# A change to a kernel

A Trainium2 kernel in raw Bass. Each change is traced through the code before it is run; then its result is given, and at the end why.

## The inputs

From the reference program:

~~~python
D_MODEL = 2048
BATCH = 1
SEQ = 256
DEPTH = 1
BRANCH_WIDTH = 1024
N_BRANCHES = 3
BLOCK_Q = 128
NORM_EPS = 1e-6
DA_HEADS = 8
DA_HEAD_DIM = 64
DA_V_DIM = 2 * DA_HEAD_DIM
ML_HEADS = 4
ML_QK_DIM = 128
ML_V_DIM = 256
ML_CONV = 4
ML_CHUNK = 64
ML_QK_WIDTH = 2 * ML_HEADS * ML_QK_DIM
DSA_HEADS = 8
DSA_LATENT = 256
DSA_V_DIM = 128
IDX_HEADS = 16
IDX_DIM = 64
IDX_TOPK_MAX = 256
IN_SPLITS = (
    DA_HEADS * 2 * DA_HEAD_DIM,
    DA_HEADS * 2 * DA_HEAD_DIM,
    DA_HEADS * DA_V_DIM,
    BRANCH_WIDTH,
    ML_QK_WIDTH,
    ML_HEADS * ML_V_DIM,
    2 * ML_HEADS,
    BRANCH_WIDTH,
    BRANCH_WIDTH,
    DSA_HEADS * DSA_LATENT,
    DSA_LATENT,
    IDX_HEADS * IDX_DIM,
    IDX_DIM,
    IDX_HEADS,
    BRANCH_WIDTH,
    N_BRANCHES * D_MODEL,
)
N_IN = sum(IN_SPLITS)
kernel_name = "hybrid_diffattn_mlstm_dsa_gated"
_drawn_inputs = setup_inputs
def setup_inputs(seed: int = 0) -> dict:
    key = jax.random.key(seed)
    ks = jax.random.split(key, 16)
    nrm = jax.random.normal
    f32 = jnp.float32
    x = nrm(ks[0], (BATCH, SEQ, D_MODEL), f32)
    pre_norm_g = 1.0 + 0.02 * nrm(ks[1], (DEPTH, D_MODEL), f32)
    w_in = nrm(ks[2], (DEPTH, D_MODEL, N_IN), f32) * (D_MODEL ** -0.5)
    da_lambda = 0.1 * nrm(ks[3], (DEPTH, 4, DA_HEAD_DIM), f32)
    da_norm_g = 1.0 + 0.02 * nrm(ks[4], (DEPTH, DA_V_DIM), f32)
    ml_conv_w = nrm(ks[5], (DEPTH, ML_CONV, ML_QK_WIDTH), f32) * (ML_CONV ** -0.5)
    ml_conv_b = 0.02 * nrm(ks[6], (DEPTH, ML_QK_WIDTH), f32)
    base = jnp.stack([jnp.zeros((ML_HEADS,), f32), jnp.linspace(3.0, 6.0, ML_HEADS, dtype=f32)])
    ml_gate_b = base[None] + 0.1 * nrm(ks[7], (DEPTH, 2, ML_HEADS), f32)
    ml_norm_g = 1.0 + 0.02 * nrm(ks[8], (DEPTH, ML_V_DIM), f32)
    dsa_kv_norm_g = 1.0 + 0.02 * nrm(ks[9], (DEPTH, DSA_LATENT), f32)
    dsa_ik_norm_g = 1.0 + 0.02 * nrm(ks[10], (DEPTH, IDX_DIM), f32)
    dsa_w_uv = nrm(ks[11], (DEPTH, DSA_HEADS, DSA_LATENT, DSA_V_DIM), f32) * (DSA_LATENT ** -0.5)
    w_branch = nrm(ks[12], (DEPTH, N_BRANCHES, BRANCH_WIDTH, D_MODEL), f32) * (BRANCH_WIDTH ** -0.5)
    w_out = nrm(ks[13], (DEPTH, D_MODEL, D_MODEL), f32) * (D_MODEL ** -0.5)
    post_norm_g = 1.0 + 0.02 * nrm(ks[14], (DEPTH, D_MODEL), f32)
    return {"x": x, "pre_norm_g": pre_norm_g, "w_in": w_in, "da_lambda": da_lambda,
            "da_norm_g": da_norm_g, "ml_conv_w": ml_conv_w, "ml_conv_b": ml_conv_b,
            "ml_gate_b": ml_gate_b, "ml_norm_g": ml_norm_g, "dsa_kv_norm_g": dsa_kv_norm_g,
            "dsa_ik_norm_g": dsa_ik_norm_g, "dsa_w_uv": dsa_w_uv, "w_branch": w_branch,
            "w_out": w_out, "post_norm_g": post_norm_g}
def setup_inputs(seed=0):
    import zlib
    import numpy as np
    out = dict(_drawn_inputs(seed))
    spreads = {}
    factors = {'da_lambda': 8.0,
     'da_norm_g': 4.81,
     'ml_conv_b': 8.0,
     'ml_norm_g': 7.666,
     'dsa_kv_norm_g': 8.0,
     'dsa_ik_norm_g': 3.815,
     'post_norm_g': 3.942}
    for name, (base, spread) in spreads.items():
        noise = np.random.default_rng([zlib.crc32(name.encode()), seed]).standard_normal(out[name].shape)
        drawn = base * np.exp(spread * noise) if base else spread * noise
        out[name] = __import__('jax').numpy.asarray(drawn.astype(out[name].dtype))
    for name, factor in factors.items():
        out[name] = (out[name] * factor).astype(out[name].dtype)
    return out
~~~

## The kernel

This version passes the check below. Parts that the changes do not touch are left out, as marked.

~~~python
import math
from contextlib import ExitStack
import concourse.bass as bass
from concourse import mybir
F32 = mybir.dt.float32
F32R = mybir.dt.float32r
ALU = mybir.AluOpType
ACT = mybir.ActivationFunctionType
AX = mybir.AxisListType
P = 128
D_MODEL = 2048
SEQ = 256
TILES = SEQ // P
KT = D_MODEL // P
WIDTH = 1024
YT = WIDTH // P
BRANCHES = 3
EPS = 1e-6
LAM_INIT = 0.8 - 0.6 * math.exp(0.0)
DA_HEADS, DA_DIM, DA_V = 8, 64, 128
ML_HEADS, ML_QK, ML_V, ML_CONV = 4, 128, 256, 4
DSA_HEADS, DSA_LATENT, DSA_V = 8, 256, 128
IDX_HEADS, IDX_DIM, TOPK = 16, 64, SEQ // 4
COL_A = 0
COL_ML_QKV = 4096
COL_ML_IF = 6144
COL_ML_OZ = 6152
COL_DSA_Q = 8200
COL_DSA_KV = 10248
COL_IQ = 10504
COL_IK = 11528
COL_DSA_Z = 11608
COL_GATES = 12632
KV0, IK0, IW0, IF0, SMALL = 0, 256, 320, 336, 344
X_LOADS = 4
GROUP = 512
UNIT_KT = 2
RING = 4
AHEAD = 4
FULL_UNITS = KT // UNIT_KT
HALF_UNITS = YT // UNIT_KT
IDX_TURNS = 2
MASKED = -1e38
TAKEN = -3e38
class Part:
    def __init__(self, unit0, group0, turns, units, groups):
        self.unit0, self.group0, self.turns, self.units, self.groups = unit0, group0, turns, units, groups
    def unit(self, i, k):
        return i * self.units + (self.unit0 + k)
    def group(self, i, k):
        return i * self.groups + (self.group0 + k)
    def next(self, turns, units, groups):
        return Part(self.unit0 + self.turns * self.units, self.group0 + self.turns * self.groups,
                    turns, units, groups)
EARLY_UNITS = {6: (0,), 7: (1, 2, 3)}
PS = Part(0, 0, 1, FULL_UNITS, 1)
PA = PS.next(4, 2 * FULL_UNITS, 2)
PB = PA.next(4, 2 * FULL_UNITS, 2)
PC = PB.next(4, 2 * FULL_UNITS, 2)
PAIR_UNITS = FULL_UNITS + HALF_UNITS
PP = [PC.next(4, PAIR_UNITS, 2)]
PP.append(PP[0].next(4, PAIR_UNITS, 2))
PP.append(PP[1].next(4, PAIR_UNITS, 2))
PO = PP[2].next(1, 4 * FULL_UNITS, 4)
ALL_UNITS = PO.unit0 + PO.units
def landed_count(part, i, k):
    use = (part.unit0 + k) // RING
    if part is PS and use < 2:
        return 48 * (use + 1)
    return i * (16 * part.units // RING) + (16 * (use - 2) + 96 + 16)
def split_span(part, k):
    n = k + AHEAD
    return SMALL if part is PS and n < FULL_UNITS else GROUP
class Steps:
    def __init__(self, engine, sem):
        self.engine, self.sem, self.base, self.k, self.per, self.i = engine, sem, 0, 0, 0, 0
    def enter(self, i, per):
        self.base, self.i, self.per, self.k = self.base + self.k, i, per, 0
    def leave(self, turns):
        assert self.k == self.per, (self.k, self.per)
        self.base, self.k, self.per, self.i = self.base + turns * self.per, 0, 0, 0
    def step(self, instruction):
        self.k += 1
        instruction.then_inc(self.sem, 1)
        self.engine.wait_ge(self.sem, self.i * self.per + (self.base + self.k))
def build(nc, x, pre_norm_g, w_in, da_lambda, da_norm_g, ml_conv_w, ml_conv_b, ml_gate_b, ml_norm_g,
          dsa_kv_norm_g, dsa_ik_norm_g, dsa_w_uv, w_branch, w_out, post_norm_g, out):
    with ExitStack() as ctx:
        def sb(name, shape, dt=F32):
            return ctx.enter_context(nc.sbuf_tensor(name, shape, dt))
        def sem(name):
            return ctx.enter_context(nc.semaphore(name))
        xhi = sb("xhi", [P, KT, SEQ], F32R)
        xlo = sb("xlo", [P, KT, SEQ], F32R)
# ... lines 95 to 97 left out
        area0 = sb("area0", [P, TILES, 4096])
# ... lines 99 to 101 left out
        mixed = sb("mixed", [P, TILES, D_MODEL])
# ... lines 103 to 109 left out
        cols = sb("cols", [P, 56])
# ... lines 111 to 116 left out
        tiny = sb("tiny", [P, 168])
# ... lines 118 to 128 left out
        sso, rstdo = tiny[:, 68:76].rearrange("p (t g) -> p t g", t=TILES), tiny[:, 76:78]
# ... lines 130 to 134 left out
        forget_t = tiny[:, 156:164].rearrange("p (t h) -> p t h", t=TILES)
        conv_h = tiny[:, 132:142].rearrange("p (a j) -> p a j", a=2)
        wait_carrier = tiny[:, 166:167]
        one = tiny[:, 142:143]
        spare = [tiny[:, 143 + n:144 + n] for n in range(10)]
        def view(base, at, *shape):
            n = 1
            for s in shape:
                n *= s
            flat = base[:, at:at + n]
            if len(shape) == 2:
                return flat.rearrange("p (a b) -> p a b", a=shape[0])
            if len(shape) == 3:
                return flat.rearrange("p (a b c) -> p a b c", a=shape[0], b=shape[1])
            return flat
        early = mixed[:, :, :].rearrange("p t n -> p (t n)")
        x_sb = mixed
        turned = area0[:, :, :].rearrange("p t n -> p (t n)")[:, 0:KT * SEQ].rearrange("p (k s) -> p k s", k=KT)
        da_q, da_k, da_v = (view(early, 256 * n, TILES, P) for n in range(3))
        da_qkT = view(early, 768, 2, SEQ)
        da_s = view(early, 1280, 2, 3 * P)
# ... lines 156 to 194 left out
        out_sb = area0[:, :, 0:D_MODEL]
        x_again = area0[:, :, D_MODEL:2 * D_MODEL]
        post_g = area1[:, 0, D_MODEL:2 * D_MODEL]
        stream = [[ctx.enter_context(nc.psum_tensor(f"stream{g}{t}", [P, GROUP], F32)) for t in range(TILES)]
                  for g in range(2)]
        M = [ctx.enter_context(nc.psum_tensor(f"mixer{n}", [P, GROUP], F32)) for n in range(4)]
        banks = [stream[0][0], stream[0][1], stream[1][0], stream[1][1], *M]
        merge_banks = M + stream[PP[2].group0 % 2] + M[0:2]
        def out_pair(g):
            return (PO.group0 + 1 + g) % 2
        x_landed = [sem(f"x_landed{n}") for n in range(X_LOADS)]
        rows_landed = sem("rows_landed")
        consts_landed = sem("consts_landed")
        raw_landed = [sem(f"raw_landed{n}") for n in range(RING)]
        uv_landed = sem("uv_landed")
        end_landed = sem("end_landed")
        stored = sem("stored")
        whi_ready = sem("whi_ready")
        wlo_ready = sem("wlo_ready")
        units_done = sem("units_done")
        banks_free = sem("banks_free")
        masks_ready = sem("masks_ready")
        dve_step, act_step, pool_step = sem("dve_step"), sem("act_step"), sem("pool_step")
        ssx_ready, msx_ready, stdx_ready = sem("ssx_ready"), sem("msx_ready"), sem("stdx_ready")
        cols_turned, cols_ready = sem("cols_turned"), sem("cols_ready")
        rstdx_ready, x_turned, h_ready = sem("rstdx_ready"), sem("x_turned"), sem("h_ready")
        xhi_ready, xlo_ready = sem("xhi_ready"), sem("xlo_ready")
        lam_sum_ready, lam_exp_ready = sem("lam_sum_ready"), sem("lam_exp_ready")
        kv_ms_ready, kv_std_ready, kv_normed = sem("kv_ms_ready"), sem("kv_std_ready"), sem("kv_normed")
# ... lines 224 to 240 left out
        gate_tanh, prod_ready, mixed_added, iw_fetched = (sem("gate_tanh"), sem("prod_ready"), sem("mixed_added"),
                                                          sem("iw_fetched"))
# ... lines 243 to 247 left out
                                                          sem("dsa_ob_ready"))
        dsa_out, dsa_y, dsa_tz = sem("dsa_out"), sem("dsa_y"), sem("dsa_tz")
        merged_psum, merged_hi, merged_lo = sem("merged_psum"), sem("merged_hi"), sem("merged_lo")
        out_copied = sem("out_copied")
        out_ss, out_ms, out_std, y_scaled, y_final = (sem("out_ss"), sem("out_ms"), sem("out_std"), sem("y_scaled"),
                                                     sem("y_final"))
        ROW_OUT = D_MODEL // GROUP
        x_d = x[0].rearrange("(t p) d -> p t d", p=P)
        out_d = out[0].rearrange("(t p) d -> p t d", p=P)
# ... lines 257 to 261 left out
        def _(sp):
            def load_group(units, part, i, k0, source, col, ahead=False, waited=False):
                for u in range(units):
                    k = k0 + u
                    slot = (part.unit0 + k) % RING
                    if not (waited and u == 0):
                        sp.wait_ge(wlo_ready, part.unit(i, k) - RING + 1 + (ahead and u == units - 1))
                    sp.dma_start(raw[:, slot, :, :],
                                 source[:, UNIT_KT * u:UNIT_KT * (u + 1), bass.ds(col, GROUP)]
                                 ).then_inc(raw_landed[slot], 16)
            def load_small(u):
                slot = u % RING
                if u >= RING:
                    sp.wait_ge(wlo_ready, u - RING + 1)
                for at, col, n in ((KV0, COL_DSA_KV, DSA_LATENT), (IK0, COL_IK, IDX_DIM + IDX_HEADS),
                                   (IF0, COL_ML_IF, 2 * ML_HEADS)):
                    sp.dma_start(raw[:, slot, :, at:at + n],
                                 w_in_d[:, UNIT_KT * u:UNIT_KT * (u + 1), col:col + n]
                                 ).then_inc(raw_landed[slot], 16)
# ... lines 281 to 312 left out
            for b in range(BRANCHES):
                if b == 1:
                    sp.wait_ge(yb_ready, ML_HEADS * TILES)
                    sp.dma_start(w_uv, dsa_w_uv[0].rearrange("h (c p) v -> p h c v", p=P)).then_inc(uv_landed, 16)
                with sp.Fori(0, PP[b].turns) as i:
                    load_group(FULL_UNITS, PP[b], i, 0, w_in_d, i * GROUP + (COL_GATES + b * D_MODEL), ahead=True)
                    load_group(HALF_UNITS, PP[b], i, FULL_UNITS, w_branch_d[b], i * GROUP, waited=True)
            sp.wait_ge(y_psum, 8)
            for t in range(TILES):
                sp.dma_start(x_again[:, t, :], x_d[:, t, :]).then_inc(end_landed, 16)
            sp.dma_start(post_g, post_norm_g[0].partition_broadcast(P)).then_inc(end_landed, 16)
            for g in range(ROW_OUT):
                load_group(FULL_UNITS, PO, 0, g * FULL_UNITS, w_out_d, g * GROUP)
            for n in range(TILES * ROW_OUT):
                t, g = n // ROW_OUT, n % ROW_OUT
                sp.wait_ge(y_final, n + 1)
                sp.dma_start(out_d[:, t, g * GROUP:(g + 1) * GROUP],
                             out_sb[:, t, g * GROUP:(g + 1) * GROUP]).then_inc(stored, 16)
            sp.wait_ge(stored, 16 * TILES * ROW_OUT)
        @block.gpsimd
        def _(pool):
            steps = Steps(pool, pool_step)
# ... lines 335 to 346 left out
            nc.gpsimd.affine_select(out=selrow[:, :, :], in_=selrow[:, :, :], compare_op=ALU.not_equal, fill=1.0,
                                    base=0, pattern=[[-1, ML_HEADS], [0, P]], channel_multiplier=1
                                    ).then_inc(masks_ready, 1)
            for b in range(8):
                pool.wait_ge(xhi_ready, b + 1)
                nc.gpsimd.tensor_tensor(xlo[:, 2 * b:2 * b + 2, :], turned[:, 2 * b:2 * b + 2, :],
                                        xhi[:, 2 * b:2 * b + 2, :].bitcast(F32), ALU.subtract).then_inc(xlo_ready, 1)
            pool.wait_ge(banks_free, 4 + 2 * PB.group0)
            pool.wait_ge(consts_landed, 6 * 16)
            def fetch_da(head, parts):
                for n in parts:
                    nc.gpsimd.tensor_copy((da_q, da_k, da_v)[n], area0[:, :, bass.ds(head * P + n * WIDTH, P)]
                                          ).then_inc(da_v_fetched if n == 2 else da_fetched, 1)
            for n, to in enumerate((da_q, da_k)):
                nc.gpsimd.tensor_copy(to, area0[:, :, n * WIDTH:n * WIDTH + P]).then_inc(da_fetched, 1)
            with pool.Fori(0, PB.turns) as i:
                for s in range(2):
# ... lines 364 to 400 left out
            with pool.Fori(0, IDX_TURNS) as i:
                for s in range(4):
                    pool.wait_ge(units_done, PP[0].unit(i, 3 * s))
                    nc.gpsimd.tensor_copy(iq_sb, area0[:, :, bass.ds(i * 512 + (2048 + P * s), P)]
                                          ).then_inc(idx_fetched, 1)
                    pool.wait_ge(idx_added, i * 16 + (4 * s + 1))
                    nc.gpsimd.tensor_copy(iw_pair, small[:, :, bass.ds(i * 8 + (IW0 + 2 * s), 2)]
                                          ).then_inc(iw_fetched, 1)
            with pool.Fori(0, PP[1].turns) as i:
                for s in range(2):
                    h = i * 2 + s
                    pool.wait_ge(units_done, PP[1].unit(i, 6 * s))
                    nc.gpsimd.tensor_copy(dsa_q, area0[:, :, bass.ds(h * DSA_LATENT, DSA_LATENT)]
                                          ).then_inc(dsa_fetched, 1)
            pool.wait_ge(end_landed, 48)
            for n in range(TILES * ROW_OUT):
                t, g = n // ROW_OUT, n % ROW_OUT
                pool.wait_ge(y_scaled, n + 1)
                to = out_sb[:, t, g * GROUP:(g + 1) * GROUP]
                nc.gpsimd.tensor_tensor(to, to, x_again[:, t, g * GROUP:(g + 1) * GROUP], ALU.add).then_inc(y_final, 1)
        @block.scalar
        def _(act):
            def round_unit(part, i, k):
                n = k + AHEAD
                slot = (part.unit0 + n) % RING
                width = SMALL if part is PS and n < FULL_UNITS else GROUP
                act.wait_ge(raw_landed[slot], landed_count(part, i, n))
                if part.unit0 + n >= RING:
                    act.wait_ge(units_done, part.unit(i, n) - RING + 1)
                nc.scalar.activation(whi[:, slot, :, 0:width], raw[:, slot, :, 0:width], ACT.Copy
                                     ).then_inc(whi_ready, 1)
            def take_group(part, i, k_end, bank_pair, to, width=GROUP):
                act.wait_ge(units_done, part.unit(i, k_end))
                for t in range(TILES):
                    nc.scalar.activation(to[t], stream[bank_pair][t][:, 0:width], ACT.Copy, scale=rstdx[:, t:t + 1]
                                         ).then_inc(banks_free, 1)
            act.wait_ge(cols_turned, 1)
            nc.scalar.activation(cols[:, :], M[0][:, 0:56], ACT.Copy).then_inc(cols_ready, 1)
            for b in range(8):
                act.wait_ge(h_ready, 2 * b + 2)
                nc.scalar.activation(xhi[:, 2 * b:2 * b + 2, :], turned[:, 2 * b:2 * b + 2, :], ACT.Copy
                                     ).then_inc(xhi_ready, 1)
                for u in EARLY_UNITS.get(b, ()):
                    round_unit(PS, 0, u - AHEAD)
            for t in range(TILES):
                nc.scalar.activation(area1[:, t, 0:D_MODEL], x_sb[:, t, :], ACT.Square,
                                     accum_out=ssx[:, t:t + 1]).then_inc(ssx_ready, 1)
            act.wait_ge(msx_ready, 1)
            nc.scalar.activation(rstdx, rstdx, ACT.Sqrt).then_inc(stdx_ready, 1)
            for u in range(FULL_UNITS):
                round_unit(PS, 0, u)
            act.wait_ge(rstdx_ready, 2)
            take_group(PS, 0, FULL_UNITS, 0, [small[:, t, :] for t in range(TILES)], SMALL)
            act.wait_ge(lam_sum_ready, 2)
# ... lines 455 to 538 left out
            def gates(part, i, n0):
                act.wait_ge(units_done, part.unit(i, FULL_UNITS))
                act.wait_ge(prod_ready, i * 2 + (2 * n0 + 2))
                for t in range(TILES):
                    nc.scalar.activation(sig[:, t, :], stream[part.group0 % 2][t][:, :], ACT.Tanh,
                                         scale=half_rstdx[:, t:t + 1]).then_inc(gate_tanh, 1)
# ... lines 545 to 566 left out
            def turn_y(n):
                for b in range(4):
                    act.wait_ge(y_psum, 4 * n + b + 1)
                    nc.scalar.activation(yhi[:, 2 * b:2 * b + 2, :], M[b][:, :].rearrange("p (k s) -> p k s", k=2),
                                         ACT.Copy).then_inc(yhi_ready, 1)
            act.wait_ge(units_done, PP[1].unit0)
            turn_y(0)
            with act.Fori(0, PP[1].turns) as i:
                for v in range(PAIR_UNITS):
# ... lines 576 to 598 left out
                    if v == FULL_UNITS - 1:
                        gates(PP[1], i, 4)
            act.wait_ge(units_done, PP[2].unit0)
            turn_y(1)
            with act.Fori(0, PP[2].turns) as i:
                for v in range(PAIR_UNITS):
                    round_unit(PP[2], i, v)
                    if v == FULL_UNITS - 1:
                        gates(PP[2], i, 8)
            for b in range(8):
                act.wait_ge(merged_psum, b + 1)
                nc.scalar.activation(xhi[:, 2 * b:2 * b + 2, :], merge_banks[b][:, :].rearrange("p (k s) -> p k s", k=2),
                                     ACT.Copy).then_inc(merged_hi, 1)
            for g in range(ROW_OUT):
                for u in range(FULL_UNITS):
                    if PO.unit0 + g * FULL_UNITS + u + AHEAD < ALL_UNITS:
                        round_unit(PO, 0, g * FULL_UNITS + u)
                act.wait_ge(units_done, PO.unit0 + (g + 1) * FULL_UNITS)
                pair = stream[out_pair(g)]
                for t in range(TILES):
                    nc.scalar.activation(mixed[:, t, 0:GROUP], pair[t][:, :], ACT.Square,
                                         accum_out=sso[:, t, g:g + 1]).then_inc(out_ss, 1)
                    nc.scalar.activation(out_sb[:, t, g * GROUP:(g + 1) * GROUP], pair[t][:, :], ACT.Copy
                                         ).then_inc(out_copied, 1)
            act.wait_ge(out_ms, 1)
            nc.scalar.activation(rstdo, rstdo, ACT.Sqrt).then_inc(out_std, 1)
        @block.vector
        def _(dve):
            steps = Steps(dve, dve_step)
            def split_unit(part, i, k):
                n = k + AHEAD
                slot = (part.unit0 + n) % RING
                width = SMALL if part is PS and n < FULL_UNITS else GROUP
                dve.wait_ge(whi_ready, part.unit(i, n) + 1)
                nc.vector.tensor_tensor(wlo[:, slot, :, 0:width], raw[:, slot, :, 0:width],
                                        whi[:, slot, :, 0:width].bitcast(F32), ALU.subtract).then_inc(wlo_ready, 1)
            nc.vector.memset(spare[0], 0.0).then_inc(banks_free, 4)
            nc.vector.memset(spare[1], 0.0).then_inc(da_o_out, 1)
# ... lines 637 to 639 left out
            nc.vector.memset(spare[6], 0.0).then_inc(dsa_y, 1)
            nc.vector.memset(spare[7], 0.0).then_inc(gate_tanh, 2)
            nc.vector.memset(spare[8], 0.0).then_inc(prod_ready, 2)
            steps.step(nc.vector.memset(one, 1.0))
            dve.wait_ge(cols_ready, 1)
            for b in range(8):
                dve.wait_ge(x_turned, b + 1)
                for k in range(2 * b, 2 * b + 2):
                    nc.vector.tensor_scalar(turned[:, k, :], banks[b][:, (k % 2) * SEQ:(k % 2 + 1) * SEQ],
                                            cols[:, 40 + k:41 + k], None, ALU.mult).then_inc(h_ready, 1)
                for u in EARLY_UNITS.get(b, ()):
                    split_unit(PS, 0, u - AHEAD)
            dve.wait_ge(ssx_ready, 2)
            nc.vector.tensor_scalar(rstdx, ssx, 1.0 / D_MODEL, EPS, ALU.mult, ALU.add).then_inc(msx_ready, 1)
            dve.wait_ge(stdx_ready, 1)
            nc.vector.reciprocal(rstdx, rstdx).then_inc(rstdx_ready, 1)
            dve.wait_ge(rstdx_ready, 1)
            nc.vector.tensor_scalar(half_rstdx, rstdx, 0.5, None, ALU.mult).then_inc(rstdx_ready, 1)
            for u in range(FULL_UNITS):
                split_unit(PS, 0, u)
# ... lines 660 to 836 left out
            def gate_branch(part, i, n0):
                dve.wait_ge(units_done, part.unit(i, PAIR_UNITS))
                dve.wait_ge(gate_tanh, i * 2 + (2 * n0 + 4))
                for t in range(TILES):
                    columns = mixed[:, t, bass.ds(i * GROUP, GROUP)]
                    nc.vector.scalar_tensor_tensor(prod[:, t, :] if n0 else columns, sig[:, t, :], 1.0,
                                                   stream[(part.group0 + 1) % 2][t][:, :], ALU.add, ALU.mult
                                                   ).then_inc(prod_ready, 1)
                if n0:
                    for t in range(TILES):
                        dve.wait_ge(prod_ready, i * 2 + (2 * n0 + t + 3))
                        columns = mixed[:, t, bass.ds(i * GROUP, GROUP)]
                        nc.vector.tensor_tensor(columns, columns, prod[:, t, :], ALU.add).then_inc(mixed_added, 1)
# ... lines 850 to 867 left out
            def carry_wait():
                nc.vector.tensor_copy(wait_carrier, causal[:, 0:1])
# ... lines 870 to 886 left out
            def turn_y(n):
                for b in range(4):
                    dve.wait_ge(yhi_ready, 4 + 4 * n + b + 1)
                    nc.vector.tensor_tensor(ylo[:, 2 * b:2 * b + 2, :], M[b][:, :].rearrange("p (k s) -> p k s", k=2),
                                            yhi[:, 2 * b:2 * b + 2, :].bitcast(F32), ALU.subtract
                                            ).then_inc(ylo_ready, 1)
# ... lines 893 to 923 left out
                steps.leave(PP[1].turns)
            turn_y(1)
            dve.wait_ge(mixed_added, 2 * PP[1].turns)
            with dve.Fori(0, PP[2].turns) as i:
                for v in range(PAIR_UNITS):
                    split_unit(PP[2], i, v)
                gate_branch(PP[2], i, 8)
            for b in range(8):
                dve.wait_ge(merged_hi, b + 1)
                nc.vector.tensor_tensor(xlo[:, 2 * b:2 * b + 2, :],
                                        merge_banks[b][:, :].rearrange("p (k s) -> p k s", k=2),
                                        xhi[:, 2 * b:2 * b + 2, :].bitcast(F32), ALU.subtract).then_inc(merged_lo, 1)
            for k in range(PO.units - AHEAD):
                split_unit(PO, 0, k)
            dve.wait_ge(out_ss, TILES * ROW_OUT)
            steps.step(nc.vector.tensor_reduce(rstdo, sso, AX.X, ALU.add))
            nc.vector.tensor_scalar(rstdo, rstdo, 1.0 / D_MODEL, EPS, ALU.mult, ALU.add).then_inc(out_ms, 1)
            dve.wait_ge(out_std, 1)
            dve.wait_ge(end_landed, 48)
            dve.wait_ge(out_copied, TILES * ROW_OUT)
            steps.step(nc.vector.reciprocal(rstdo, rstdo))
            for n in range(TILES * ROW_OUT):
                t, g = n // ROW_OUT, n % ROW_OUT
                to = out_sb[:, t, g * GROUP:(g + 1) * GROUP]
                nc.vector.scalar_tensor_tensor(to, to, rstdo[:, t:t + 1], post_g[:, g * GROUP:(g + 1) * GROUP],
                                               ALU.mult, ALU.mult).then_inc(y_scaled, 1)
        @block.tensor
        def _(pe):
            def multiply(part, i, k, u, units, bank_pair, left_hi, left_lo, width=GROUP):
                slot = (part.unit0 + k) % RING
                pe.wait_ge(wlo_ready, part.unit(i, k) + 1)
                for j in range(UNIT_KT):
                    kt = UNIT_KT * u + j
                    first, final = kt == 0, kt == UNIT_KT * units - 1
                    for t in range(TILES):
                        to = stream[bank_pair][t][:, 0:width]
                        tokens = slice(t * P, (t + 1) * P)
                        high, low = whi[:, slot, j, 0:width], wlo[:, slot, j, 0:width]
                        nc.tensor.matmul(to, left_hi[:, kt, tokens], high, start=first, stop=False)
                        nc.tensor.matmul(to, left_hi[:, kt, tokens], low, start=False, stop=False)
                        last = nc.tensor.matmul(to, left_lo[:, kt, tokens], high, start=False, stop=final)
                last.then_inc(units_done, 1)
            def open_banks(part, i, k):
                pe.wait_ge(banks_free, i * (2 * part.groups) + (2 * (part.group0 + k) + 2))
# ... lines 968 to 970 left out
            def turn_x(b):
                if b % 2 == 0:
                    pe.wait_ge(x_landed[b // 2], 16)
                if b == 4:
                    pe.wait_ge(cols_ready, 1)
                for j in range(2):
                    for t in range(TILES):
                        kt = 2 * b + j
                        last = nc.tensor.transpose(banks[b][:, j * SEQ + t * P:j * SEQ + (t + 1) * P],
                                                   x_sb[:, t, kt * P:(kt + 1) * P], ident[:, :])
                last.then_inc(x_turned, 1)
            for b in range(8):
                turn_x(b)
            pe.wait_ge(h_ready, 4)
            for u in range(FULL_UNITS):
                pe.wait_ge(xlo_ready, u + 1)
                multiply(PS, 0, u, u, FULL_UNITS, 0, xhi, xlo, SMALL)
            with pe.Fori(0, PA.turns) as i:
                for g in range(2):
# ... lines 990 to 1090 left out
            def gate_units(part, i, v, n0):
                if v == 0:
                    pe.wait_ge(gate_tanh, i * 2 + (2 * n0 + 2))
                multiply(part, i, v, v, FULL_UNITS, part.group0 % 2, xhi, xlo)
            def branch_units(part, i, v, n0, ylo_count):
                if v == FULL_UNITS:
                    pe.wait_ge(prod_ready, i * 2 + (2 * n0 + 2))
                    pe.wait_ge(banks_free, 4 + 2 * PP[0].group0)
                    pe.wait_ge(ylo_ready, ylo_count)
                multiply(part, i, v, v - FULL_UNITS, HALF_UNITS, (part.group0 + 1) % 2, yhi, ylo)
            def turn_y(area):
                for b in range(4):
                    for j in range(2):
                        for t in range(TILES):
                            kt = 2 * b + j
                            last = nc.tensor.transpose(M[b][:, j * SEQ + t * P:j * SEQ + (t + 1) * P],
                                                       area[:, t, 3 * WIDTH + kt * P:3 * WIDTH + (kt + 1) * P],
                                                       ident[:, :])
                    last.then_inc(y_psum, 1)
# ... lines 1110 to 1196 left out
            def turn_merged(b):
                for j in range(2):
                    for t in range(TILES):
                        kt = 2 * b + j
                        last = nc.tensor.transpose(merge_banks[b][:, j * SEQ + t * P:j * SEQ + (t + 1) * P],
                                                   mixed[:, t, kt * P:(kt + 1) * P], ident[:, :])
                last.then_inc(merged_psum, 1)
            pe.wait_ge(gate_tanh, 2 + 2 * 4 * BRANCHES)
            pe.wait_ge(mixed_added, 2 * (4 * (BRANCHES - 1) - 1))
            for b in range(6):
                turn_merged(b)
            for g in range(ROW_OUT):
                if g == 0:
                    pe.wait_ge(prod_ready, 2 + 2 * 4 * BRANCHES)
                elif g == 1:
                    pe.wait_ge(merged_lo, 6)
                else:
                    pe.wait_ge(out_copied, TILES * (g - 1))
                for u in range(FULL_UNITS):
                    if g == 0:
                        pe.wait_ge(merged_lo, u + 1)
                    multiply(PO, 0, g * FULL_UNITS + u, u, FULL_UNITS, out_pair(g), xhi, xlo)
                    if g == 0 and u == 1:
                        pe.wait_ge(mixed_added, 2 * 4 * (BRANCHES - 1))
                        turn_merged(6)
                        turn_merged(7)
_INS = ["x", "pre_norm_g", "w_in", "da_lambda", "da_norm_g", "ml_conv_w", "ml_conv_b", "ml_gate_b", "ml_norm_g",
        "dsa_kv_norm_g", "dsa_ik_norm_g", "dsa_w_uv", "w_branch", "w_out", "post_norm_g"]
def kernel(**inputs):
    import numpy as np
    import concourse.bacc as bacc
    from concourse.bass_utils import run_bass_kernel_spmd
    nc = bacc.Bacc("TRN2", target_bir_lowering=False, num_devices=1)
    arrays, args = {}, []
    for name in _INS:
        a = np.ascontiguousarray(inputs[name])
        arrays[f"in_{name}"] = a
        args.append(nc.dram_tensor(f"in_{name}", a.shape, mybir.dt.from_np(a.dtype), kind="ExternalInput").ap())
    out = nc.dram_tensor("out_0", (1, SEQ, D_MODEL), F32, kind="ExternalOutput").ap()
    build(nc, *args, out)
    result = run_bass_kernel_spmd(nc, [arrays], core_ids=[0])
    return result.results[0]["out_0"]
~~~

## The check

Each version is built for the chip and then run in the instruction-level simulator with its race detector on. The run must end, and the outputs must be finite and agree with the reference within bounds. A version can fail by a data race, a semaphore race, a deadlock, NaN or inf, wrong values, a read of memory that it has not written, or a refusal by the build. The simulator fills memory that was never written with NaN and refuses most reads of bytes that still belong to an earlier tile. The race detector takes semaphore waits and drains, with what follows from them, as order. Queue order serves between TensorE's matmuls and transposes, except in the row-tile case below; on another engine it does not order a compute instruction's write after an earlier compute instruction's read, whatever the distance. It also counts as data races, when nothing orders them, two engines on one PSUM bank and 32-partition quadrant, reads included; two matmuls from different row tiles of one tiling mode into one bank and quadrant; and two Pool instructions in which different Q7 cores both read or both write the same 16 partitions, the cores being counted from each operand's start partition. A wait on an engine's compute instruction covers its earlier compute instructions. Most reads of SBUF or PSUM bytes last written under another tensor's name are refused, padding included.

## Change 1, to the kernel above

~~~diff
--- before.py
+++ after.py
@@ -52,7 +52,7 @@
     def next(self, turns, units, groups):
         return Part(self.unit0 + self.turns * self.units, self.group0 + self.turns * self.groups,
                     turns, units, groups)
-EARLY_UNITS = {6: (0,), 7: (1, 2, 3)}
+EARLY_UNITS = {5: (0,), 7: (1, 2, 3)}
 PS = Part(0, 0, 1, FULL_UNITS, 1)
 PA = PS.next(4, 2 * FULL_UNITS, 2)
 PB = PA.next(4, 2 * FULL_UNITS, 2)
@@ -63,6 +63,8 @@
 PP.append(PP[1].next(4, PAIR_UNITS, 2))
 PO = PP[2].next(1, 4 * FULL_UNITS, 4)
 ALL_UNITS = PO.unit0 + PO.units
+FINAL_DVE = ((0, slice(0, 2 * GROUP)), (0, slice(2 * GROUP, 4 * GROUP)), (1, slice(0, GROUP)))
+FINAL_POOL = ((1, slice(3 * GROUP, 4 * GROUP)), (1, slice(2 * GROUP, 3 * GROUP)), (1, slice(GROUP, 2 * GROUP)))
 def landed_count(part, i, k):
     use = (part.unit0 + k) // RING
     if part is PS and use < 2:
@@ -135,6 +137,7 @@
         forget_t = tiny[:, 156:164].rearrange("p (t h) -> p t h", t=TILES)
         conv_h = tiny[:, 132:142].rearrange("p (a j) -> p a j", a=2)
         wait_carrier = tiny[:, 166:167]
+        sqrt_first = tiny[:, 167:168]
         one = tiny[:, 142:143]
         spare = [tiny[:, 143 + n:144 + n] for n in range(10)]
         def view(base, at, *shape):
@@ -149,7 +152,6 @@
             return flat
         early = mixed[:, :, :].rearrange("p t n -> p (t n)")
         x_sb = mixed
-        turned = area0[:, :, :].rearrange("p t n -> p (t n)")[:, 0:KT * SEQ].rearrange("p (k s) -> p k s", k=KT)
         da_q, da_k, da_v = (view(early, 256 * n, TILES, P) for n in range(3))
         da_qkT = view(early, 768, 2, SEQ)
         da_s = view(early, 1280, 2, 3 * P)
@@ -199,9 +201,8 @@
                   for g in range(2)]
         M = [ctx.enter_context(nc.psum_tensor(f"mixer{n}", [P, GROUP], F32)) for n in range(4)]
         banks = [stream[0][0], stream[0][1], stream[1][0], stream[1][1], *M]
-        merge_banks = M + stream[PP[2].group0 % 2] + M[0:2]
         def out_pair(g):
-            return (PO.group0 + 1 + g) % 2
+            return (PP[2].group0 + g) % 2
         x_landed = [sem(f"x_landed{n}") for n in range(X_LOADS)]
         rows_landed = sem("rows_landed")
         consts_landed = sem("consts_landed")
@@ -217,7 +218,7 @@
         dve_step, act_step, pool_step = sem("dve_step"), sem("act_step"), sem("pool_step")
         ssx_ready, msx_ready, stdx_ready = sem("ssx_ready"), sem("msx_ready"), sem("stdx_ready")
         cols_turned, cols_ready = sem("cols_turned"), sem("cols_ready")
-        rstdx_ready, x_turned, h_ready = sem("rstdx_ready"), sem("x_turned"), sem("h_ready")
+        rstdx_ready, x_turned = sem("rstdx_ready"), sem("x_turned")
         xhi_ready, xlo_ready = sem("xhi_ready"), sem("xlo_ready")
         lam_sum_ready, lam_exp_ready = sem("lam_sum_ready"), sem("lam_exp_ready")
         kv_ms_ready, kv_std_ready, kv_normed = sem("kv_ms_ready"), sem("kv_std_ready"), sem("kv_normed")
@@ -248,9 +249,8 @@
                                                           sem("dsa_ob_ready"))
         dsa_out, dsa_y, dsa_tz = sem("dsa_out"), sem("dsa_y"), sem("dsa_tz")
         merged_psum, merged_hi, merged_lo = sem("merged_psum"), sem("merged_hi"), sem("merged_lo")
-        out_copied = sem("out_copied")
-        out_ss, out_ms, out_std, y_scaled, y_final = (sem("out_ss"), sem("out_ms"), sem("out_std"), sem("y_scaled"),
-                                                     sem("y_final"))
+        out_taken, out_ss, out_ms, out_std = sem("out_taken"), sem("out_ss"), sem("out_ms"), sem("out_std")
+        rstdo_ready, y_scaled, y_dve, y_pool = sem("rstdo_ready"), sem("y_scaled"), sem("y_dve"), sem("y_pool")
         ROW_OUT = D_MODEL // GROUP
         x_d = x[0].rearrange("(t p) d -> p t d", p=P)
         out_d = out[0].rearrange("(t p) d -> p t d", p=P)
@@ -323,12 +323,12 @@
             sp.dma_start(post_g, post_norm_g[0].partition_broadcast(P)).then_inc(end_landed, 16)
             for g in range(ROW_OUT):
                 load_group(FULL_UNITS, PO, 0, g * FULL_UNITS, w_out_d, g * GROUP)
-            for n in range(TILES * ROW_OUT):
-                t, g = n // ROW_OUT, n % ROW_OUT
-                sp.wait_ge(y_final, n + 1)
-                sp.dma_start(out_d[:, t, g * GROUP:(g + 1) * GROUP],
-                             out_sb[:, t, g * GROUP:(g + 1) * GROUP]).then_inc(stored, 16)
-            sp.wait_ge(stored, 16 * TILES * ROW_OUT)
+            for ended, parts, n in ((y_dve, FINAL_DVE, 0), (y_pool, FINAL_POOL, 0), (y_dve, FINAL_DVE, 1),
+                                    (y_pool, FINAL_POOL, 1), (y_dve, FINAL_DVE, 2), (y_pool, FINAL_POOL, 2)):
+                t, columns = parts[n]
+                sp.wait_ge(ended, n + 1)
+                sp.dma_start(out_d[:, t, columns], out_sb[:, t, columns]).then_inc(stored, 16)
+            sp.wait_ge(stored, 16 * (len(FINAL_DVE) + len(FINAL_POOL)))
         @block.gpsimd
         def _(pool):
             steps = Steps(pool, pool_step)
@@ -347,10 +347,6 @@
             nc.gpsimd.affine_select(out=selrow[:, :, :], in_=selrow[:, :, :], compare_op=ALU.not_equal, fill=1.0,
                                     base=0, pattern=[[-1, ML_HEADS], [0, P]], channel_multiplier=1
                                     ).then_inc(masks_ready, 1)
-            for b in range(8):
-                pool.wait_ge(xhi_ready, b + 1)
-                nc.gpsimd.tensor_tensor(xlo[:, 2 * b:2 * b + 2, :], turned[:, 2 * b:2 * b + 2, :],
-                                        xhi[:, 2 * b:2 * b + 2, :].bitcast(F32), ALU.subtract).then_inc(xlo_ready, 1)
             pool.wait_ge(banks_free, 4 + 2 * PB.group0)
             pool.wait_ge(consts_landed, 6 * 16)
             def fetch_da(head, parts):
@@ -413,11 +409,10 @@
                     nc.gpsimd.tensor_copy(dsa_q, area0[:, :, bass.ds(h * DSA_LATENT, DSA_LATENT)]
                                           ).then_inc(dsa_fetched, 1)
             pool.wait_ge(end_landed, 48)
-            for n in range(TILES * ROW_OUT):
-                t, g = n // ROW_OUT, n % ROW_OUT
+            for n, (t, columns) in enumerate(FINAL_POOL):
                 pool.wait_ge(y_scaled, n + 1)
-                to = out_sb[:, t, g * GROUP:(g + 1) * GROUP]
-                nc.gpsimd.tensor_tensor(to, to, x_again[:, t, g * GROUP:(g + 1) * GROUP], ALU.add).then_inc(y_final, 1)
+                to = out_sb[:, t, columns]
+                nc.gpsimd.tensor_tensor(to, to, x_again[:, t, columns], ALU.add).then_inc(y_pool, 1)
         @block.scalar
         def _(act):
             def round_unit(part, i, k):
@@ -437,9 +432,10 @@
             act.wait_ge(cols_turned, 1)
             nc.scalar.activation(cols[:, :], M[0][:, 0:56], ACT.Copy).then_inc(cols_ready, 1)
             for b in range(8):
-                act.wait_ge(h_ready, 2 * b + 2)
-                nc.scalar.activation(xhi[:, 2 * b:2 * b + 2, :], turned[:, 2 * b:2 * b + 2, :], ACT.Copy
-                                     ).then_inc(xhi_ready, 1)
+                act.wait_ge(x_turned, b + 1)
+                for k in range(2 * b, 2 * b + 2):
+                    nc.scalar.activation(xhi[:, k, :], banks[b][:, (k % 2) * SEQ:(k % 2 + 1) * SEQ], ACT.Copy,
+                                         scale=cols[:, 40 + k:41 + k]).then_inc(xhi_ready, 1)
                 for u in EARLY_UNITS.get(b, ()):
                     round_unit(PS, 0, u - AHEAD)
             for t in range(TILES):
@@ -605,23 +601,32 @@
                     round_unit(PP[2], i, v)
                     if v == FULL_UNITS - 1:
                         gates(PP[2], i, 8)
-            for b in range(8):
+            def merged_high(b):
                 act.wait_ge(merged_psum, b + 1)
-                nc.scalar.activation(xhi[:, 2 * b:2 * b + 2, :], merge_banks[b][:, :].rearrange("p (k s) -> p k s", k=2),
+                nc.scalar.activation(xhi[:, 2 * b:2 * b + 2, :], M[b % 4][:, :].rearrange("p (k s) -> p k s", k=2),
                                      ACT.Copy).then_inc(merged_hi, 1)
+            for b in range(4):
+                merged_high(b)
+            act.wait_ge(lam_sum_ready, 2)
+            nc.scalar.activation(sqrt_first, one, ACT.Sqrt)
             for g in range(ROW_OUT):
                 for u in range(FULL_UNITS):
+                    if g == 0 and u == 2:
+                        for b in range(4, 8):
+                            merged_high(b)
                     if PO.unit0 + g * FULL_UNITS + u + AHEAD < ALL_UNITS:
                         round_unit(PO, 0, g * FULL_UNITS + u)
                 act.wait_ge(units_done, PO.unit0 + (g + 1) * FULL_UNITS)
-                pair = stream[out_pair(g)]
                 for t in range(TILES):
-                    nc.scalar.activation(mixed[:, t, 0:GROUP], pair[t][:, :], ACT.Square,
+                    nc.scalar.activation(mixed[:, t, 0:GROUP], stream[out_pair(g)][t][:, :], ACT.Square,
                                          accum_out=sso[:, t, g:g + 1]).then_inc(out_ss, 1)
-                    nc.scalar.activation(out_sb[:, t, g * GROUP:(g + 1) * GROUP], pair[t][:, :], ACT.Copy
-                                         ).then_inc(out_copied, 1)
             act.wait_ge(out_ms, 1)
             nc.scalar.activation(rstdo, rstdo, ACT.Sqrt).then_inc(out_std, 1)
+            act.wait_ge(rstdo_ready, 1)
+            act.wait_ge(out_taken, TILES * ROW_OUT)
+            for t, columns in FINAL_POOL:
+                nc.scalar.activation(out_sb[:, t, columns], out_sb[:, t, columns], ACT.Copy, scale=rstdo[:, t:t + 1]
+                                     ).then_inc(y_scaled, 1)
         @block.vector
         def _(dve):
             steps = Steps(dve, dve_step)
@@ -643,10 +648,11 @@
             steps.step(nc.vector.memset(one, 1.0))
             dve.wait_ge(cols_ready, 1)
             for b in range(8):
-                dve.wait_ge(x_turned, b + 1)
                 for k in range(2 * b, 2 * b + 2):
-                    nc.vector.tensor_scalar(turned[:, k, :], banks[b][:, (k % 2) * SEQ:(k % 2 + 1) * SEQ],
-                                            cols[:, 40 + k:41 + k], None, ALU.mult).then_inc(h_ready, 1)
+                    dve.wait_ge(xhi_ready, k + 1)
+                    nc.vector.scalar_tensor_tensor(xlo[:, k, :], banks[b][:, (k % 2) * SEQ:(k % 2 + 1) * SEQ],
+                                                   cols[:, 40 + k:41 + k], xhi[:, k, :].bitcast(F32),
+                                                   ALU.mult, ALU.subtract).then_inc(xlo_ready, 1)
                 for u in EARLY_UNITS.get(b, ()):
                     split_unit(PS, 0, u - AHEAD)
             dve.wait_ge(ssx_ready, 2)
@@ -924,29 +930,45 @@
                 steps.leave(PP[1].turns)
             turn_y(1)
             dve.wait_ge(mixed_added, 2 * PP[1].turns)
-            with dve.Fori(0, PP[2].turns) as i:
+            with dve.Fori(0, PP[2].turns - 1) as i:
                 for v in range(PAIR_UNITS):
                     split_unit(PP[2], i, v)
                 gate_branch(PP[2], i, 8)
-            for b in range(8):
+            for v in range(PAIR_UNITS):
+                split_unit(PP[2], PP[2].turns - 1, v)
+            def merged_low(b):
                 dve.wait_ge(merged_hi, b + 1)
-                nc.vector.tensor_tensor(xlo[:, 2 * b:2 * b + 2, :],
-                                        merge_banks[b][:, :].rearrange("p (k s) -> p k s", k=2),
+                nc.vector.tensor_tensor(xlo[:, 2 * b:2 * b + 2, :], M[b % 4][:, :].rearrange("p (k s) -> p k s", k=2),
                                         xhi[:, 2 * b:2 * b + 2, :].bitcast(F32), ALU.subtract).then_inc(merged_lo, 1)
-            for k in range(PO.units - AHEAD):
-                split_unit(PO, 0, k)
+            merged_low(0)
+            merged_low(1)
+            gate_branch(PP[2], PP[2].turns - 1, 8)
+            merged_low(2)
+            merged_low(3)
+            dve.wait_ge(end_landed, 48)
+            for g in range(ROW_OUT):
+                for u in range(FULL_UNITS):
+                    if g == 0 and u == 2:
+                        for b in range(4, 8):
+                            merged_low(b)
+                    if PO.unit0 + g * FULL_UNITS + u + AHEAD < ALL_UNITS:
+                        split_unit(PO, 0, g * FULL_UNITS + u)
+                dve.wait_ge(units_done, PO.unit0 + (g + 1) * FULL_UNITS)
+                for t in range(TILES):
+                    columns = slice(g * GROUP, (g + 1) * GROUP)
+                    nc.vector.tensor_tensor(out_sb[:, t, columns], stream[out_pair(g)][t][:, :], post_g[:, columns],
+                                            ALU.mult).then_inc(out_taken, 1)
             dve.wait_ge(out_ss, TILES * ROW_OUT)
             steps.step(nc.vector.tensor_reduce(rstdo, sso, AX.X, ALU.add))
             nc.vector.tensor_scalar(rstdo, rstdo, 1.0 / D_MODEL, EPS, ALU.mult, ALU.add).then_inc(out_ms, 1)
             dve.wait_ge(out_std, 1)
-            dve.wait_ge(end_landed, 48)
-            dve.wait_ge(out_copied, TILES * ROW_OUT)
-            steps.step(nc.vector.reciprocal(rstdo, rstdo))
-            for n in range(TILES * ROW_OUT):
-                t, g = n // ROW_OUT, n % ROW_OUT
-                to = out_sb[:, t, g * GROUP:(g + 1) * GROUP]
-                nc.vector.scalar_tensor_tensor(to, to, rstdo[:, t:t + 1], post_g[:, g * GROUP:(g + 1) * GROUP],
-                                               ALU.mult, ALU.mult).then_inc(y_scaled, 1)
+            nc.vector.reciprocal(rstdo, rstdo).then_inc(rstdo_ready, 1)
+            dve.wait_ge(rstdo_ready, 1)
+            dve.wait_ge(out_taken, TILES * ROW_OUT)
+            for t, columns in FINAL_DVE:
+                to = out_sb[:, t, columns]
+                nc.vector.scalar_tensor_tensor(to, to, rstdo[:, t:t + 1], x_again[:, t, columns],
+                                               ALU.mult, ALU.add).then_inc(y_dve, 1)
         @block.tensor
         def _(pe):
             def multiply(part, i, k, u, units, bank_pair, left_hi, left_lo, width=GROUP):
@@ -981,9 +1003,9 @@
                 last.then_inc(x_turned, 1)
             for b in range(8):
                 turn_x(b)
-            pe.wait_ge(h_ready, 4)
+            pe.wait_ge(xlo_ready, 4)
             for u in range(FULL_UNITS):
-                pe.wait_ge(xlo_ready, u + 1)
+                pe.wait_ge(xlo_ready, UNIT_KT * (u + 1))
                 multiply(PS, 0, u, u, FULL_UNITS, 0, xhi, xlo, SMALL)
             with pe.Fori(0, PA.turns) as i:
                 for g in range(2):
@@ -1198,28 +1220,29 @@
                 for j in range(2):
                     for t in range(TILES):
                         kt = 2 * b + j
-                        last = nc.tensor.transpose(merge_banks[b][:, j * SEQ + t * P:j * SEQ + (t + 1) * P],
+                        last = nc.tensor.transpose(M[b % 4][:, j * SEQ + t * P:j * SEQ + (t + 1) * P],
                                                    mixed[:, t, kt * P:(kt + 1) * P], ident[:, :])
                 last.then_inc(merged_psum, 1)
-            pe.wait_ge(gate_tanh, 2 + 2 * 4 * BRANCHES)
             pe.wait_ge(mixed_added, 2 * (4 * (BRANCHES - 1) - 1))
-            for b in range(6):
+            for b in range(4):
                 turn_merged(b)
             for g in range(ROW_OUT):
                 if g == 0:
+                    pe.wait_ge(gate_tanh, 2 + 2 * 4 * BRANCHES)
+                elif g == 1:
                     pe.wait_ge(prod_ready, 2 + 2 * 4 * BRANCHES)
-                elif g == 1:
-                    pe.wait_ge(merged_lo, 6)
                 else:
-                    pe.wait_ge(out_copied, TILES * (g - 1))
+                    pe.wait_ge(out_taken, TILES * (g - 1))
+                    pe.wait_ge(out_ss, TILES * (g - 1))
                 for u in range(FULL_UNITS):
                     if g == 0:
                         pe.wait_ge(merged_lo, u + 1)
                     multiply(PO, 0, g * FULL_UNITS + u, u, FULL_UNITS, out_pair(g), xhi, xlo)
                     if g == 0 and u == 1:
                         pe.wait_ge(mixed_added, 2 * 4 * (BRANCHES - 1))
-                        turn_merged(6)
-                        turn_merged(7)
+                        pe.wait_ge(merged_lo, 4)
+                        for b in range(4, 8):
+                            turn_merged(b)
 _INS = ["x", "pre_norm_g", "w_in", "da_lambda", "da_norm_g", "ml_conv_w", "ml_conv_b", "ml_gate_b", "ml_norm_g",
         "dsa_kv_norm_g", "dsa_ik_norm_g", "dsa_w_uv", "w_branch", "w_out", "post_norm_g"]
 def kernel(**inputs):
~~~

### Trace

1. The hunks in order.
- `EARLY_UNITS` rounds unit 0 at b=5 instead of b=6.
- `FINAL_DVE` and `FINAL_POOL` are new (t, columns) lists.
- `sqrt_first` takes `tiny[:, 167:168]`. `turned` goes.
- `merge_banks` goes, and `out_pair` now starts from `PP[2].group0`.
- `h_ready`, `out_copied` and `y_final` go. `out_taken`, `rstdo_ready`, `y_dve` and `y_pool` come.
- sp stores six parts.
- Pool loses the xlo loop and adds x on `FINAL_POOL` only.
- ACT writes `xhi` straight from `banks[b]`, one k at a time. DVE writes `xlo` straight from `banks[b]`.
- The merge is split 4+4 over `M`. DVE's last PP[2] turn is peeled.
- ACT squares the output banks while DVE multiplies them by `post_g`. The final scaling is split over ACT and DVE.
- PE's waits follow these changes.

2. `EARLY_UNITS`, b=5: `round_unit(PS, 0, -4)` gives n=0, slot 0, width 344. It waits `raw_landed[0]` at 48, which is three DMAs of 16 from `load_small(0)`. No `units_done` wait applies, as 0 < RING. DVE's matching `split_unit` waits `whi_ready` 1. Both engines take the units in the order 0, then 1, 2, 3, so the counts still agree.

3. Names and shapes. `tiny` is [P, 168], so column 167 exists, and no printed view covers it. `sqrt_first` is written and not read in the printed lines. Its source `one` is written by DVE's `steps.step(nc.vector.memset(one, 1.0))`. ACT waits `lam_sum_ready` 2 before using it; the increment is in lines left out, and the Sqrt may be covered by it. The scale `cols[:, 40 + k:41 + k]` is a [P, 1] operand, with k to 15 giving column 55 of 56. DVE's `scalar_tensor_tensor` has one PSUM tensor and one SBUF tensor, which the Trainium skill's PSUM page allows (at most one tensor input from PSUM).

4. New prologue, b=0. PE's four transposes fill `banks[0]` = `stream[0][0]`: k=0 in columns 0:256, k=1 in columns 256:512. The last one increments `x_turned` to 1. ACT runs `act.wait_ge(x_turned, b + 1)` once, then two activations:
   - k=0 reads `banks[0][:, 0:256]` and raises `xhi_ready` to 1.
   - k=1 reads `banks[0][:, 256:512]` and raises it to 2.

   DVE for k=0 runs `dve.wait_ge(xhi_ready, k + 1)`, that is 1, then reads `banks[0][:, 0:256]`.

5. Can ACT's k=1 read and DVE's k=0 read meet? DVE is released by ACT's k=0 activation. ACT's k=1 activation has no wait on `xlo_ready` or on anything else from DVE, and DVE's k=0 instruction does not wait for `xhi_ready` 2. So neither is ordered against the other. The two column ranges are disjoint, yet each bank is 2 KiB, or 512 fp32 per partition, and both ranges lie in that one bank on all 128 partitions. The Trainium skill's PSUM page states that two engines on one bank and quadrant collide even on disjoint columns, with ScalarE read against VectorE read included. The check counts reads too.

6. Does another bank escape? Middle trip b=4: `banks[4]` is M[0]. `x_turned` 5 releases ACT for k=8 and k=9. DVE k=8 waits `xhi_ready` 9, which is ACT's k=8. ACT's k=9 is again free to run beside it. Last trip b=7, M[3]: DVE k=14 waits 15, while ACT's k=15 raises 16. The pattern repeats for all eight banks. For odd k the DVE wait (for example 2 at k=1) covers both ACT reads, so only the even k is exposed. In the old code ACT read `turned` in SBUF and only DVE read these banks; that separation has gone.

7. PE's side of the prologue: `pe.wait_ge(xlo_ready, 4)` covers k=0..3, hence banks 0 and 1, before PS writes `stream[0]`. `xlo_ready` at 2(u+1) reaches 16 for u=7, equal to DVE's 16 increments. M[0] also holds `cols` until `cols_ready`, and PE still waits for that at b=4. These close.

8. Groups: PS 0, PA 1, PB 9, PC 17, PP 25, 33, 41, PO 49. `out_pair(0)` = 41 % 2 = 1, the pair that the gates use. PE waits `gate_tanh` 26 for it, which is the initial 2 plus 24, covering ACT's last Tanh. At g=1 pair 0 is used after `prod_ready` 26, covering DVE's last read. At g=2 it waits `out_taken` 2 and `out_ss` 2, and at g=3 both at 4. PE against the readers is ordered.

9. Output banks, g=0. ACT waits `units_done` 352 (`PO.unit0` = 344, plus 8) and reads `stream[1][0]`, then `stream[1][1]`, with Square. DVE waits for the same 352 and reads the same tile for t=0, then t=1, in `tensor_tensor(... post_g ...)`. ACT increments only `out_ss`, which DVE waits for after all four groups. DVE increments `out_taken`, which ACT waits for only after its Sqrt. Nothing separates the two reads of one bank at g=0, and g=3 has the same form at 376. This is a second collision of the kind found in step 5.

10. Merge order, for a deadlock. After PP[2] turn 2, `mixed_added` is 8+6 = 14, which PE asks for. `turn_merged` 0..3 reads columns 0:1024, while the peeled turn writes 1536:2048. ACT makes `merged_high` 0..3. DVE does lows 0 and 1, then the last `gate_branch` on `units_done` 344, already reached by PE, then lows 2 and 3. PE's units 344 and 345 need `wlo_ready` 345 and 346; the last PP[2] split reaches unit 347. PE then meets `mixed_added` 16 and `merged_lo` 4. ACT's round of unit 348 waits `units_done` 345, and that of 349 waits 346. Both come before the second four transposes, so no cycle forms.

11. M reuse: `merged_lo` 4 covers the lows, each of which waited for its high, so banks M[0..3] are free for b=4..7. Within one merged bank DVE waits `merged_hi` b+1, which is ACT's only read of it. That handoff is sound, unlike step 5's.

12. Final parts: DVE takes t=0 whole and t=1 columns 0:512; ACT and Pool take t=1 columns 1536:2048, 1024:1536 and 512:1024. Together they cover 2 × 2048 columns once. `rstdo_ready`, `out_taken` 8 and `y_scaled` order the accesses. sp waits 96 in `stored`, matching six DMAs.

13. Weighing: values and counts look right and no hang appears, so the fault is one of ordering. The earliest is in the prologue, where ACT's read of k=2b+1 and DVE's read of k=2b share a bank with no order in either direction. ACT runs its second activation straight after the first, so the overlap is to be expected as well as permitted. The output banks repeat it. The forecast is a data race in the form of a PSUM bank conflict.

Verdict before the run: it fails with a data race (chance of passing: 3 in 100).

### Result

The version failed with a data race.

~~~text
RaceCondition: Single-core race (core 0)
READ(cols) without proper synchronization with prior op WRITE(cols) which is Activation instruction #1, but this READ is only synchronized with Activation instructions through #0.
Prior Instruction I-1427 : ACT Activation wait:S[cols_turned]>=1 out=[dt.float32@cols_set:[[56, 128], [1, 56]]] in=[dt.float32@mixer0_set:[[512, 128], [1, 56]], 0, 1, 0] func=ActivationFunctionType.Copy  update:S[cols_ready]++1
Current Instruction I-1429 : ACT Activation wait:S[x_turned]>=1 out=[dt.float32r@xhi_set:[[4096, 128], [1, 256]]] in=[dt.float32@stream00_set:[[512, 128], [1, 256]], 0, dt.float32@cols_set+40:[[56, 128], [1, 1]], 0] func=ActivationFunctionType.Copy  update:S[xhi_ready]++1
~~~

## Trying a fix

The message sets ACT's first `xhi` activation, waiting `x_turned` 1, against ACT's own Copy into `cols`, Activation #1, which raises `cols_ready`. The read is synchronized only through #0. The change added `scale=cols[:, 40 + k:41 + k]` on ACT; only DVE read `cols` there before, after `dve.wait_ge(cols_ready, 1)`. PE waits for `cols_ready` only at b=4, so `x_turned` 1 does not carry it. ACT needs its own wait, and one directly after the Copy serves all sixteen reads. Steps 5 and 9 found two more unordered pairs that the same rewrite made: DVE's even-k read against ACT's odd-k read of `banks[b]`, and both engines' reads of one output bank. DVE must wait for both `xhi_ready` increments of a bank, and for that tile's `out_ss`.

~~~diff
--- before.py
+++ after.py
@@ -432,4 +432,5 @@
             act.wait_ge(cols_turned, 1)
             nc.scalar.activation(cols[:, :], M[0][:, 0:56], ACT.Copy).then_inc(cols_ready, 1)
+            act.wait_ge(cols_ready, 1)
             for b in range(8):
                 act.wait_ge(x_turned, b + 1)
@@ -650,5 +651,5 @@
             for b in range(8):
                 for k in range(2 * b, 2 * b + 2):
-                    dve.wait_ge(xhi_ready, k + 1)
+                    dve.wait_ge(xhi_ready, 2 * b + 2)
                     nc.vector.scalar_tensor_tensor(xlo[:, k, :], banks[b][:, (k % 2) * SEQ:(k % 2 + 1) * SEQ],
                                                    cols[:, 40 + k:41 + k], xhi[:, k, :].bitcast(F32),
@@ -957,4 +958,5 @@
                 for t in range(TILES):
                     columns = slice(g * GROUP, (g + 1) * GROUP)
+                    dve.wait_ge(out_ss, TILES * g + t + 1)
                     nc.vector.tensor_tensor(out_sb[:, t, columns], stream[out_pair(g)][t][:, :], post_g[:, columns],
                                             ALU.mult).then_inc(out_taken, 1)
~~~

ACT now waits for its Copy before any scale read. `xhi_ready` 2b+2 reaches 16 at b=7, and `out_ss` 2g+t+1 reaches 8, both equal to ACT's increments. ACT waits for nothing from DVE between the two reads of a bank, and PE's g=2 and g=3 waits concern groups already taken, so no cycle appears. The remaining risk is a race in the rewritten tail or against left-out lines that the first message hid. Chance of passing: 80 in 100.

The patched version passed the check.

The pass confirms that the three added or changed waits together leave no race or deadlock that the check finds; no run tested one hunk alone, and the patched version was not run on a chip. The patch cures the fault. The prologue and output hunks give up only the overlap of DVE and ACT within one bank, and the change's new split of the work stays. The printed lines show no further place to mend.

## Why change 1 failed

The rule behind the message: on an engine other than TensorE, queue order does not make a same-engine read see an earlier write; a wait or a drain must order the read after the write. Before the change DVE did this multiply, behind its own `dve.wait_ge(cols_ready, 1)`.

The Trainium skill's VectorE page agrees: a ScalarE accumulator output used as the next op's `scale` was read stale on trn2. Here the output is an ordinary one, so a chip is likely exposed when `x_turned` is already reached as the Copy issues; not run.

The trace in hindsight. The forecast of a data race was right, but in the form of a PSUM bank conflict it was wrong. No step tested who orders ACT's own write of `cols` before its `scale` read; step 3 checked only the operand's shape and column 55 of 56.

Step 13 is false: "The earliest is in the prologue, where ACT's read of k=2b+1 and DVE's read of k=2b share a bank". The reported race comes earlier, on SBUF `cols` and on ACT alone.

The collisions of steps 5, 6 and 9 follow from the code and the PSUM page, but no message shows them. The patched version orders both pairs, so its pass does not tell whether the check would have reported them.

Step 3's doubt about `lam_sum_ready` rested on left-out lines; that wait and the Sqrt after it are unchanged in the patched version, which passed.

To carry over. When a multiply moves to the engine that itself wrote the scale operand, check that a wait or a drain orders the read after that write. The wait may be on the write itself or on a later compute instruction of the same engine; a wait on another engine's work counts only if that work is itself ordered after the write.
